# A change to a kernel

A Trainium2 kernel in raw Bass. Each change is traced through the code before it is run; then its result is given, and at the end why.

## The inputs

From the reference program:

~~~python
D_MODEL = 1024
BATCH = 1
SEQ = 1024
DEPTH = 1
CHUNK = 64
HEAD_DIM = 64
PLE_DIM = 256
EPS = 1e-6
A_HEADS = 8
A_KV_HEADS = 2
A_GROUP = A_HEADS // A_KV_HEADS
A_WINDOW = 128
A_BAND_CHUNKS = A_WINDOW // CHUNK
A_WIDTH = A_HEADS * HEAD_DIM
A_QKV = (A_HEADS + 2 * A_KV_HEADS) * HEAD_DIM
B_HEADS = 16
B_HEAD_DIM = 64
B_WIDTH = B_HEADS * B_HEAD_DIM
B_GROUPS = 2
B_STATE = 128
B_CONV = 4
B_XBC = B_WIDTH + 2 * B_GROUPS * B_STATE
B_IN = B_WIDTH + B_XBC + B_HEADS
C_HEADS = 8
C_WIDTH = C_HEADS * HEAD_DIM
C_LEFT_CHUNKS = 8
C_BAND_CHUNKS = C_LEFT_CHUNKS + 1
C_REL_FUTURE = CHUNK - 1
C_REL_PAST = 256
C_REL_SIZE = C_REL_FUTURE + C_REL_PAST + 1
C_QKV = 3 * C_WIDTH
MIX_WIDTH = A_WIDTH + B_WIDTH + C_WIDTH
IN_WIDTH = A_QKV + B_IN + C_QKV
PEER_HEADS = 8
PEER_KEYS = 128
PEER_EXPERTS = PEER_KEYS * PEER_KEYS
PEER_KEY_DIM = 256
PEER_TOPK = 16
PEER_TOKEN_BLOCK = 128
kernel_name = "hybrid_stream_swa_ssd_chunkrel_peer"
~~~

The reference program's inputs, by name, type and shape:

~~~text
x: float32 [1, 1024, 1024]
p: float32 [1, 1, 1024, 256]
mix_norm: float32 [1, 1024]
w_in: float32 [1, 1024, 4880]
a_q_norm: float32 [1, 64]
a_k_norm: float32 [1, 64]
a_sinks: float32 [1, 8]
a_out_norm: float32 [1, 512]
b_conv_w: float32 [1, 4, 1536]
b_conv_b: float32 [1, 1536]
b_dt_bias: float32 [1, 16]
b_a_log: float32 [1, 16]
b_d: float32 [1, 16]
b_out_norm: float32 [1, 1024]
c_q_norm: float32 [1, 64]
c_k_norm: float32 [1, 64]
c_rel_bias: float32 [1, 8, 320]
c_out_norm: float32 [1, 512]
w_out: float32 [1, 2048, 1024]
ffn_norm: float32 [1, 1024]
peer_w_query: float32 [1, 1024, 2048]
peer_sub_keys: float32 [1, 8, 2, 128, 128]
peer_u: float32 [1, 16384, 1024]
peer_v: float32 [1, 16384, 1024]
ple_norm: float32 [1, 1024]
ple_w_gate: float32 [1, 1024, 1024]
ple_w_proj: float32 [1, 256, 1024]
~~~

## The kernel

This version passes the check below. Parts that the changes do not touch are left out, as marked.

~~~python
from contextlib import ExitStack
import numpy as np
import concourse.bass as bass
from concourse import mybir
F32 = mybir.dt.float32
U32 = mybir.dt.uint32
ALU = mybir.AluOpType
ACT = mybir.ActivationFunctionType
AX = mybir.AxisListType
P = 128
SEQ, D = 1024, 1024
TILES = SEQ // P
DCH = D // P
CHUNK, HD = 64, 64
EPS = 1e-6
NEG = -1e30
A_HEADS, A_KV = 8, 2
A_WIDTH, A_QKV = 512, 768
A_PAIRS = A_HEADS // 2
B_WIDTH, B_HEADS, B_GROUPS, B_CONV = 1024, 16, 2, 4
B_HALF = B_WIDTH // B_GROUPS
B_XBC = 1536
XCH = B_XBC // P
# ... lines 24 to 32 left out
GT = 2
GROUPS = TILES // GT
NG = GT * P
RW, UNIT, WCH = 3, 512, 4
RU, RV, Q = 7, 9, 4
STEPS = P // Q
MORE_U, MORE_V = 4, 4
KEPT = 2
GROW_U, GROW_V = 742, 702
# ... lines 42 to 48 left out
LAST = TILES - 1
QUERY_UNITS = 4
LATER = dict(PE=0, ACT=0, DVE=0, SP=0)
# ... lines 52 to 58 stand in the diff
        self.eng, self.sem, self.n = eng, sem, 0
    def link(self, ins):
        self.n += 1
        ins.then_inc(self.sem, 1)
        self.eng.wait_ge(self.sem, self.n)
def blend(*lists):
    at = [((i + 0.5) / len(steps), n, i) for n, steps in enumerate(lists) for i in range(len(steps))]
# ... lines 66 to 68 left out
def tiles_of(g):
    return range(g * GT, g * GT + GT)
# ... lines 71 to 76 left out
    for n, (_, t) in enumerate(c_items(g, half)):
# ... lines 78 to 98 left out
def projected_steps(g):
    turn = lambda kind: [("c_turn", t, kind) for t in tiles_of(g)]
# ... lines 101 to 112 left out
    for half in range(2):
# ... lines 114 to 116 left out
        for u, parts in enumerate(units):
# ... lines 118 to 135 left out
def scan_steps(t):
    halves = lambda kind: [(kind, t, c) for c in range(B_GROUPS)]
# ... lines 138 to 147 left out
def own_o(t, *parts):
    steps = [("o1", t, c, part) for c, part in parts or o_order(t // GT)[6 if t >= GT else 2:]]
    if t >= GT:
        return steps
    return [st for step in steps for st in [step] + [("o_add", *step[1:3])] * (step[3] == 3)]
def query_steps(g, units):
    out = []
# ... lines 155 to 161 stand in the diff
            out = out[:-2] + [("n1", g + 1)] + out[-2:]
        if u == QUERY_UNITS - 1 and g + 1 < GROUPS:
            out = out[:-2] + [("n1_r", g + 1)] + out[-2:]
        out += [(st, t, u) for st in ("q_t", "q_s") for t in tiles_of(g)]
    return out
def front_steps(g):
    out = [] if g else [("n1", g), ("n1_r", g)]
    out += [("n1_t", t, half) for t in tiles_of(g) for half in range(2)]
# ... lines 170 to 176 left out
    first, second = (scan_steps(t) for t in tiles_of(g))
    gates = [("z_gate", t) for t in tiles_of(g)]
    turned = [[("y_t", "b", t, half) for half in range(2)] for t in tiles_of(g)]
    mixed = [("y_t", which, t, 0) for which in "ac" for t in tiles_of(g)]
    if g == 0:
        beside = blend([[step] for step in c[2:]], [silu + z[1:2], first[:1] + z[2:3]])
# ... lines 183 to 194 stand in the diff
def turned_norm(t):
    return [("n2_t", t, half) for half in range(2)]
def first_tile():
# ... lines 198 to 211 stand in the diff
def norm_no(t):
    return t if t < GT else GT - 1 + t // GT
PACE = dict(n1=0.2, n1_r=0.2, n1_t=1.2, p=4.7, a_k=0.7, a_turn=1.2, c_turn=1.2, a_s=0.9, a_t=1.2, a_v=0.9, c_s=1.2, c_u=1.2, c_v=0.9, x=3.7,
            dt=1.8, cs=0.4, z=4.7, zh=4.7, y_n=9.0, b_seg=1.4, b_turn=1.2, b_cb=1.0, b_off=4.0, b_diag=3.5, b_state=0.6, y_t=1.2, b_n=12.0, o=4.7, n2=4.0, o1=1.8, p1=1.8,
            n2_t=1.2, q_t=1.2, q_s=1.2)
# ... lines 217 to 247 left out
    return step[0] not in ("g_in", "g_p", "g_ple")
# ... lines 249 to 257 left out
def beside_slots():
# ... lines 259 to 263 left out
        for step in steps:
            put(n, step)
    for i, step in enumerate(late):
        put(18 + 8 * i // len(late), step)
    for g, (begin, end) in zip(range(1, GROUPS), FRONT_SPANS):
        steps = front_steps(g) + query_steps(g, range(QUERY_UNITS))
        cost = np.cumsum([PACE.get(st[0], 0.2) for st in steps])
        n, first, last = begin, slot_time(begin), slot_time(end)
        for step, c in zip(steps, cost):
# ... lines 273 to 280 left out
        for i, step in enumerate(gate_steps(t)):
            put(n + (4 if n < SEQ else 6) * i, step)
    for i, step in enumerate(step for step in gate_steps(LAST) if not needs_sum(step)):
        put(SLOTS - 24 + 4 * i, step)
    return todo
def whole_program(later):
    out, todo = before_slots(), beside_slots()
    for n in range(SLOTS):
# ... lines 289 to 295 stand in the diff
        return [n - early]
    return [n - BEHIND] if n >= BEHIND + RV else []
# ... lines 298 to 300 left out
class BankPlan:
    def __init__(self):
        self.filled, self.copied, self.banks, self.used = {}, {}, {}, {}
        self.last, self.held, self.turn = {}, {}, 0
    def take(self, key, pool, width, copies, counted=True, hold=False):
        free = [b for b in pool if b not in self.held.values()]
        places = [(b,) for b in free] if width == 1 else [(b, b + 1) for b in free if b % 2 == 0 and b + 1 in free]
        place = min(places, key=lambda banks: (max(self.used.get(b, -1) for b in banks), banks))
        name = "b" + "".join(str(b) for b in place)
        waits = sorted({self.last[b] for b in place if b in self.last})
        begin = self.copied.get(name, 0)
        self.banks[key] = Bank(name, self.filled.get(name, 0), waits, begin, begin + copies)
        self.filled[name] = self.filled.get(name, 0) + counted
        self.copied[name] = begin + copies
        self.turn += 1
        for b in place:
            self.last[b] = (name, begin + copies)
            self.used[b] = self.turn
            if hold:
                self.held[key, b] = b
# ... lines 321 to 324 left out
def plan_banks():
    plan = BankPlan()
    copies_of = dict(akv=3, aq=2, ck=2, cq=2, cv=1)
    singles = dict(n1_t=1, a_k=GT, a_turn=1, c_turn=1, a_t=1, c_u=1, x=3, z=1, dt=1, b_turn=2, b_cb=2, b_off=1, b_diag=1,
# ... lines 329 to 334 left out
    for n, step in order:
# ... lines 336 to 374 left out
        elif kind in ("a_s", "c_s"):
# ... lines 376 to 386 left out
        elif kind == "c_o":
            plan.release(("c_out", at[0], at[1]))
        elif kind in ("g_mm", "g_ple") and at[1] == 0:
# ... lines 390 to 396 stand in the diff
            at_un = sorted({plan.last[b] for b in (6, 7) if b in plan.last})
    return plan, at_acc, at_un
# ... lines 399 to 404 left out
class Trunk:
    def __init__(self, nc, ctx, io):
# ... lines 407 to 409 left out
        plan, self.acc_before, self.un_before = plan_banks()
# ... lines 411 to 416 left out
        self.ps = ctx.enter_context(nc.psum_tensor("ps", [P, 8, 512], F32))
# ... lines 418 to 421 left out
        HB = GT * B_HEADS
        self.ident = sb("ident", [P, P])
        self.tri = sb("tri", [P, P])
# ... lines 425 to 431 stand in the diff
        self.hist = sb("hist", [P, XCH, B_CONV - 1])
        self.dist = sb("dist", [P, 2 * P])
# ... lines 434 to 437 left out
        self.gain_row = sb("gain_row", [P, D])
        self.front = sb("front", [P, 26118])
# ... lines 440 to 460 left out
        self.uT = cut(6144, 2048).rearrange("p (c n) -> p c n", n=NG)
# ... lines 462 to 464 left out
        in_yT = lambda at, n: cut(8192 + at, n)
        arena = lambda at, n: cut(18432 + at, n)
        self.x_in = in_yT(2048, 2048).rearrange("p (b n) -> p b n", n=D)
        self.a_logits = in_yT(0, 1024).rearrange("p (b s n) -> p b s n", b=2, s=2)
        self.pT_a = in_yT(1024, 1024).rearrange("p (b k n) -> p b k n", b=2, n=P)
        self.a_bias = in_yT(2048, 2048).rearrange("p (h n) -> p h n", n=2 * P)
        self.c_logits = in_yT(0, 1280).rearrange("p (b n) -> p b n", n=C_KEYS)
        self.pT_c = in_yT(1280, 1024).rearrange("p (b k n) -> p b k n", b=2, n=P)
        self.c_bias = in_yT(2304, 1280).rearrange("p (b n) -> p b n", n=C_KEYS)
        self.q = in_yT(0, 1024).rearrange("p (b n) -> p b n", n=UNIT)
        self.seg = in_yT(1024, 2048).rearrange("p (h l) -> p h l", l=P)
        self.xdt = cut(6144, 1024)
        self.xend = cut(7168, 1024)
        self.qT_a = arena(0, 1024).rearrange("p (a n) -> p a n", n=NG)
        self.third_logits = arena(0, C_KEYS)
        self.qT_c = arena(1024, 1024).rearrange("p (a n) -> p a n", n=NG)
# ... lines 481 to 488 left out
        self.raw = arena(7168, 518).rearrange("p (b n) -> p b n", n=NG + B_CONV - 1)
        self.junk = arena(7168, 512)
        self.y_b = arena(2048, 2048).rearrange("p (t n) -> p t n", n=B_WIDTH)
        self.bnat = arena(7168, 256)
        self.cbm = arena(7424, 256)
        self.skT = arena(0, 2048).rearrange("p (h k) -> p h k", k=PK)
        self.un = arena(2048, 2048).rearrange("p (t n) -> p t n", n=D)
        self.h = arena(4096, 2048).rearrange("p (t n) -> p t n", n=D)
        self.qT = arena(6144, 1024).rearrange("p (b n) -> p b n", n=UNIT)
        self.head_row = in_yT(0, REL_SIZE)[0:C_HEADS]
        self.ext = in_yT(320, C_NEAR + P)[0:C_HEADS]
        self.neg = in_yT(1216, 512)
        self.wg = cut(0, 8192).rearrange("p (c n) -> p c n", n=D)
# ... lines 502 to 514 left out
        self.rs = sb("rs", [P, TILES])
# ... lines 516 to 527 left out
        self.halves = sb("halves", [P, 2, TOPK])
# ... lines 529 to 540 left out
        self.after = dram("after", (SEQ, D))
# ... lines 542 to 565 left out
        self.filled = {p: sem(f"filled_{p}") for p in used}
        self.copied = {p: sem(f"copied_{p}") for p in used}
# ... lines 568 to 575 left out
        (self.consts_in, self.row_in, self.tile_here, self.tile_held, self.h_out, self.scores_taken, self.consts_made, self.a_dist, self.ext_made,
         self.ext_out, self.skew_out, self.skew_cut, self.far_made, self.a_bias_full, self.sub_here, self.rows_ready,
         self.qk_ready, self.sink_turned, self.zeroed, self.steps_made, self.row_gain_in, self.act_link, self.dve_link, self.w_free, self.n1_root,
         self.n1_rs, self.xn_full, self.sq_sum, self.rooted, self.hn_full, self.a_p_full, self.se_full, self.se_exp,
# ... lines 580 to 586 stand in the diff
            "consts_in row_in tile_here tile_held h_out scores_taken consts_made a_dist ext_made "
            "ext_out skew_out skew_cut far_made a_bias_full sub_here rows_ready "
            "qk_ready sink_turned zeroed steps_made row_gain_in act_link dve_link w_free n1_root "
            "n1_rs xn_full sq_sum rooted hn_full a_p_full se_full se_exp "
# ... lines 591 to 597 stand in the diff
    def const_parts(self):
        at, parts = 0, []
        for n in CONSTS.values():
            parts.append(self.consts[:, at:at + n])
            at += n
        return parts
    def u_slot(self, n):
        if n < GROW_U:
            return self.u_ring[:, n % RU, :], self.u_in[n % RU], n // RU * 16 + 16
        turn, slot = divmod(n - GROW_U, RU + MORE_U)
# ... lines 608 to 610 left out
    def h_of(self, t):
        return self.tile_io[:, t, :] if t < GT else self.h[:, t % GT, :]
# ... lines 613 to 631 left out
    def v_slot(self, n):
        if n < GROW_V:
            return self.v_ring[:, n % RV, :], self.v_in[n % RV], n // RV * 16 + 16
        turn, slot = divmod(n - GROW_V, RV + MORE_V)
# ... lines 636 to 638 left out
def sync_program(nc, sp, k, io):
    x = io["x"][0]
    rows = lambda ap, t: ap[t * P:(t + 1) * P, :]
    pitch = C_NEAR + P
    every = k.c_bias_all.rearrange("q (h m) -> q h m", h=C_HEADS)
    def filled(key):
        b = k.bank[key]
        sp.wait_ge(k.filled[b.place], b.n + 1)
    def copied(key):
        b = k.bank[key]
        sp.wait_ge(k.copied[b.place], b.done)
# ... lines 650 to 685 left out
    def repeat_bias_rows():
        sp.wait_ge(k.ext_out, 32)
        sp.dma_start(k.skew.rearrange("h (q m) -> h q m", q=P), k.ext_rows.unsqueeze(1).broadcast_to([C_HEADS, P, pitch])).then_inc(k.skew_out, 16)
# ... lines 689 to 694 left out
    def before_out(g):
# ... lines 696 to 699 left out
        for lt in range(GT):
            sp.dma_start(k.h_of(g * GT + lt), rows(x, g * GT + lt)).then_inc(k.h_in[lt], 16)
        if g == 0:
            sp.dma_start(k.gain_row[:], io["ffn_norm"][0].partition_broadcast(P)).then_inc(k.row_gain_in, 16)
# ... lines 704 to 710 stand in the diff
                filled(("o", g, 1, lt))
            for t in tiles_of(g + 1):
# ... lines 713 to 717 left out
    def stream_in(t):
# ... lines 719 to 723 left out
        sp.dma_start(k.tile_io[:, t % 2, :], rows(k.stream, t)).then_inc(k.tile_here, 16)
    def gate_weights():
        for lt in range(GT):
# ... lines 727 to 729 left out
    def gate_tile(t):
        if t:
            filled(("g_p", t - 1))
        sp.dma_start(k.p_tok, rows(io["p"][0, 0], t)).then_inc(k.p_in, 16)
        if t < LAST - KEPT:
# ... lines 735 to 737 left out
            sp.dma_start(k.hg[:, t % 2, :], rows(k.after, t)).then_inc(k.hg_in[t % 2], 16)
# ... lines 739 to 743 left out
        for half in range(2):
# ... lines 745 to 747 left out
    for step in whole_program(LATER["SP"]):
# ... lines 749 to 800 left out
        for turn in k.block_end.get(step, ()):
# ... lines 802 to 808 left out
    fill.link(nc.gpsimd.affine_select(out=k.ident[:], in_=k.ident[:], compare_op=ALU.not_equal, fill=1.0, base=0,
                                      pattern=[[-1, P]], channel_multiplier=1))
    fill.link(nc.gpsimd.memset(k.tri[:], 1.0))
    fill.link(nc.gpsimd.affine_select(out=k.tri[:], in_=k.tri[:], compare_op=ALU.is_ge, fill=0.0, base=0,
                                      pattern=[[1, P]], channel_multiplier=-1))
# ... lines 814 to 825 left out
        for lt in range(GT):
# ... lines 827 to 838 left out
        row, here, _ = k.u_slot(n)
# ... lines 840 to 851 left out
        row, here, _ = k.v_slot(n)
# ... lines 853 to 860 left out
def scalar_program(nc, act, k):
    chain = Chain(act, k.act_link)
    act_fn = nc.scalar.activation
    def filled(key):
        b = k.bank[key]
        act.wait_ge(k.filled[b.place], b.n + 1)
        return b, k.place[b.place], k.copied[b.place]
    def copied(key):
        b = k.bank[key]
        act.wait_ge(k.copied[b.place], b.done)
    def root(mean, width):
        return act_fn(mean, mean, ACT.Sqrt, bias=k.eps[:, 0:1], scale=1.0 / width)
# ... lines 873 to 878 left out
        for lt in range(GT):
# ... lines 880 to 883 left out
    def n1_scale(g):
        for lt in range(GT):
            act.wait_ge(k.n1_rs, GT * g + lt + 1)
            act_fn(k.xn[:, lt, :], k.x_in[:, lt, :], ACT.Copy, scale=k.ms[:, lt:lt + 1]).then_inc(k.xn_full, 1)
    def a_bias(g):
# ... lines 889 to 891 left out
        for i in range(A_HEADS):
            slope = float(np.float32(2.0 ** (-8.0 * (i + 1) / A_HEADS)))
            act_fn(k.a_bias[:, i, :], k.dist[:], ACT.Copy, scale=slope).then_inc(k.a_bias_full, 1)
    def squares(g, unit, lt, src, n, copied_):
# ... lines 896 to 898 left out
        act_fn(k.sq[:, o % 2, 0:n], src, ACT.Square).then_inc(copied_, 1)
    def project(g, unit, half):
        if half == 0:
            return
        for lt, t in enumerate(tiles_of(g)):
            _, ps, copied_ = filled(("p", g, unit, lt))
            if unit == "akv":
                squares(g, unit, lt, ps[:, 0:P], P, copied_)
                act_fn(k.kn_a[:, lt, :], ps[:, 0:P], ACT.Copy).then_inc(copied_, 1)
                act_fn(k.v_a[:, t % 3, :], ps[:, P:2 * P], ACT.Copy).then_inc(copied_, 1)
            elif unit == "aq":
                squares(g, unit, lt, ps, UNIT, copied_)
                act_fn(k.qn_a[:, lt].rearrange("p a s d -> p s a d"), ps.rearrange("p (s a d) -> p s a d", s=2, d=HD),
                       ACT.Copy).then_inc(copied_, 1)
            elif unit == "cv":
                act_fn(k.v_c[:, t % 6, :], ps, ACT.Copy).then_inc(copied_, 1)
            elif unit in ("ck", "cq"):
# ... lines 916 to 926 stand in the diff
        at, n = dict(a=(0, 20), ck=(20, 16), cq=(36, 16))[kind]
        root(k.hm[:, at:at + n], HD).then_inc(k.rooted, 1)
    def gains():
        act.wait_ge(k.qk_ready, 2)
    def a_k(g):
        if g == 0:
            gains()
        _, ps, copied_ = filled(("a_k", g))
        for lt, t in enumerate(tiles_of(g)):
            act_fn(k.kT_a[:, t % 3, :], ps[:, lt * P:(lt + 1) * P], ACT.Copy, scale=k.qk_gain[:, 1:2]).then_inc(copied_, 1)
    def a_turn(t):
        _, ps, copied_ = filled(("a_turn", t))
        lt = t % GT
        act_fn(k.qT_a[:, :, lt * P:(lt + 1) * P], ps.rearrange("p (a n) -> p a n", n=P), ACT.Copy, scale=k.qk_gain[:, 0:1]).then_inc(copied_, 1)
    def c_turn(t, kind):
        _, ps, copied_ = filled(("c_turn", t, kind))
        lt = t % GT
        dst, gain = ((k.kT_c[:, :, t % 6, :], k.qk_gain[:, 3:4]) if kind == "ck" else
                     (k.qT_c[:, :, lt * P:(lt + 1) * P], k.qk_gain[:, 2:3]))
        act_fn(dst, ps.rearrange("p (a n) -> p a n", n=P), ACT.Copy, scale=gain).then_inc(copied_, 1)
    def a_s(t, p):
        o, lt = t * A_PAIRS + p, t % GT
        n = min(t + 1, 2) * P
        copied(("a_s", t, p))
        for side in range(2):
            i = p + 4 * side
            part = k.a_logits[:, o % 2, side, 0:n]
            act_fn(part, part, ACT.Exp, bias=k.a_neg[:, lt, i:i + 1], scale=-1.0, accum_out=k.a_sum[:, lt, i:i + 1]).then_inc(k.a_p_full, 1)
    def copy_turned(key, no, n):
        _, ps, copied_ = filled(key)
        act_fn((k.pT_a if key[0] == "a_t" else k.pT_c)[:, no % 2, 0:n, :], ps[:, 0:n * P].rearrange("p (k n) -> p k n", n=P), ACT.Copy).then_inc(copied_, 1)
    def a_sinks(t):
        act.wait_ge(k.se_full, t + 1)
        part = k.a_sink[:, t % GT, :]
        act_fn(part, part, ACT.Exp, scale=-1.0).then_inc(k.se_exp, 1)
    def c_s(g, half, n):
        i, t = c_items(g, half)[n]
        o, lt = (g * 2 + half) * 8 + n, t % GT
        copied(("c_s", g, half, n))
        part = k.c_logits_of(o)[:, 0:len(c_keys(t)) * P]
        act_fn(part, part, ACT.Exp, bias=k.c_neg[:, lt, i:i + 1], scale=-1.0, accum_out=k.c_sum[:, lt, i:i + 1]).then_inc(k.c_p_full, 1)
    def x_copy(g, c):
        _, ps, copied_ = filled(("x", g, c))
# ... lines 970 to 993 left out
        b, ps, copied_ = filled(("cs", g))
# ... lines 995 to 1003 left out
        _, ps, copied_ = filled(("z", t, u))
        act_fn(k.z_of(t // GT)[:, t % GT, u * UNIT:(u + 1) * UNIT], ps, ACT.Copy).then_inc(copied_, 1)
    def y_n(g):
# ... lines 1007 to 1010 left out
        parts = [y[:, lt, :] for y in (k.y_a, k.y_c) for lt in range(GT)]
        for i, part in enumerate(parts):
# ... lines 1013 to 1015 left out
        for i, part in enumerate(parts):
            act_fn(part, part, ACT.Copy, scale=k.ms[:, 2 + i:3 + i]).then_inc(k.yn_full, 1)
    def b_seg_part(t, i):
        g, lt = divmod(t, GT)
        b, ps, copied_ = filled(("b_seg", t, i))
# ... lines 1021 to 1035 left out
        lt, seg = t % GT, k.seg_of(t)
# ... lines 1037 to 1041 left out
        act_fn(seg, seg, ACT.Exp, scale=-1.0).then_inc(k.seg_exp, 1)
# ... lines 1043 to 1047 left out
    def b_turn(t, c):
        b, ps, copied_ = filled(("b_turn", t, c))
        copied(("y_t", "b", t - GT, 1))
        act.wait_ge(copied_, b.begin + 1)
        scale_heads(k.y_b[:, t % GT, c * B_HALF:(c + 1) * B_HALF], ps, k.rows[:, 2, :], c * 8).then_inc(copied_, 1)
    def b_off(t, c):
        _, ps, copied_ = filled(("b_off", t, c))
        scale_heads(k.xend[:, c * B_HALF:(c + 1) * B_HALF], ps, k.from_start, t % GT * B_HEADS + c * 8).then_inc(copied_, 1)
    def b_cb(t):
        b, ps, copied_ = filled(("b_cb", t))
        act.wait_ge(copied_, b.begin + 1)
        act_fn(k.bnat, ps[:, 0:2 * P], ACT.Copy).then_inc(copied_, 1)
    def z_silu(g):
# ... lines 1061 to 1063 left out
        act_fn(k.z_of(g), k.z_of(g), ACT.Silu).then_inc(k.z_full, 1)
    def b_n(t, n):
        act.wait_ge(k.gated, t + n)
        if t >= GT:
            act.wait_ge(k.bn_full, t)
        at = 6 + t % GT
# ... lines 1070 to 1074 left out
        for i in range(n):
            y = k.y_b[:, t % GT + i, :]
            act_fn(y, y, ACT.Copy, scale=k.ms[:, at + i:at + i + 1]).then_inc(k.bn_full, 1)
    def n2(t, n):
        g = t // GT
        for lt in range(t % GT, t % GT + n):
            copied(("o", g, 1, lt))
        for i in range(t, t + n):
            chain.link(act_fn(k.un[:, i % GT, :], k.h_of(i), ACT.Square, accum_out=k.rs[:, i:i + 1]))
        root(k.rs[:, t:t + n], D).then_inc(k.n2_root, 1)
    def hold(t):
# ... lines 1086 to 1095 stand in the diff
    def q_s(t, u):
        _, ps, copied_ = filled(("q_s", t, u))
        if t >= 2:
            act.wait_ge(k.scores_taken, (t - 2) * PH + 2 * u + 2)
        act_fn(k.scores[:, t % 2, 2 * u:2 * u + 2, :], ps.rearrange("p (h n) -> p h n", h=2), ACT.Copy).then_inc(copied_, 1)
    def g_exp(kk):
# ... lines 1102 to 1104 left out
        act_fn(k.gexp[:], k.best[:], ACT.Exp, bias=k.negbest[:, 0:1], accum_out=k.gsum[:, 0:1]).then_inc(k.gexp_full, 1)
    def gelu(m):
        act.wait_ge(k.u_free, (m + 1) * PART)
        part = k.dots[:, m // PARTS % 2, m % PARTS * PART:(m % PARTS + 1) * PART]
        act_fn(part, part, ACT.Gelu).then_inc(k.gelu_full, 1)
    def w_turn(m):
        _, ps, copied_ = filled(("w_turn", m))
        act_fn(k.wT[:], ps[:, 0:PART], ACT.Copy).then_inc(copied_, 1)
    def rows_of_values(m):
        _, ps, copied_ = filled(("rows", m))
# ... lines 1115 to 1117 left out
        act_fn(k.idx_v[:, m % 2, :], ps[:, 0:PART], ACT.Copy).then_inc(copied_, 1)
    def copy_scaled(key, dst, gains):
        _, ps, copied_ = filled(key)
        for c in range(4):
            act_fn(dst[:, c, :], ps[:, c * P:(c + 1) * P], ACT.Copy, scale=gains[:, c:c + 1]).then_inc(copied_, 1)
# ... lines 1123 to 1128 stand in the diff
    def g_t(t, half):
        four = slice(4 * half, 4 * half + 4)
        copy_scaled(("g_t", t, half), k.fT[:, four, :], k.ple_gain[:, four])
    spread = k.spread[:, 32:].rearrange("k (b c q m) -> k b c q m", b=2, c=EDGE, q=Q)
    def spread_weights(b):
# ... lines 1134 to 1138 left out
        for s in range(Q):
            own = slice(s * PART, (s + 1) * PART)
            src = k.wT[own, :].rearrange("k (q c) -> k c q", q=Q)[:, b % 2 * EDGE:(b % 2 + 1) * EDGE, :]
            act_fn(spread[own, b % 2, :, :, s], src, ACT.Copy).then_inc(k.spread_full, 1)
    def g_root(t):
# ... lines 1144 to 1151 left out
        chain.link(act_fn(k.g_square, k.sum_of(t), ACT.Square, accum_out=k.g_ms[:, 0:1]))
        root(k.g_ms[:, 0:1], D).then_inc(k.g_root, 1)
    def g_p(t):
        _, ps, copied_ = filled(("g_p", t))
        act_fn(k.p_T, ps[:, 0:PLE].rearrange("p (c n) -> p c n", n=P), ACT.Copy).then_inc(copied_, 1)
    def g_sig(t):
        b, ps, copied_ = filled(("g_mm", t))
# ... lines 1159 to 1164 left out
        for half in range(2):
# ... lines 1166 to 1168 left out
    for step in whole_program(LATER["ACT"]):
# ... lines 1170 to 1223 left out
            z_silu(*at)
        elif kind == "b_n":
# ... lines 1226 to 1232 stand in the diff
        elif kind == "q_t":
            q_t(*at)
        elif kind == "q_s":
# ... lines 1236 to 1258 left out
def vector_program(nc, dve, k):
    chain = Chain(dve, k.dve_link)
    tt, ts, stt = nc.vector.tensor_tensor, nc.vector.tensor_scalar, nc.vector.scalar_tensor_tensor
# ... lines 1262 to 1265 left out
    def filled(key):
        b = k.bank[key]
        dve.wait_ge(k.filled[b.place], b.n + 1)
        return b, k.place[b.place], k.copied[b.place]
    def copied(key):
        b = k.bank[key]
        dve.wait_ge(k.copied[b.place], b.done)
# ... lines 1273 to 1297 left out
    def n1_t(t, half):
        if t == 0 and half == 0:
            dve.wait_ge(k.consts_in, 16)
        _, ps, copied_ = filled(("n1_t", t, half))
        lt = t % GT
# ... lines 1303 to 1305 left out
        for lt in range(GT):
# ... lines 1307 to 1311 left out
    def head_roots(g, kind):
        dve.wait_ge(k.rooted, k.root_no["root", g, kind] + 1)
        at, n = dict(a=(0, 20), ck=(20, 16), cq=(36, 16))[kind]
        chain.link(nc.vector.reciprocal(k.hm[:, at:at + n], k.hm[:, at:at + n]))
        for lt in range(GT):
            if kind == "a":
# ... lines 1318 to 1322 left out
                scale = k.hm[:, lt * 10:lt * 10 + 8].rearrange("p (s a) -> p s a", s=2).unsqueeze(3).broadcast_to([P, 2, 4, HD])
# ... lines 1324 to 1328 left out
    def a_s(t, p):
        _, ps, copied_ = filled(("a_s", t, p))
        o, (g, lt) = t * A_PAIRS + p, divmod(t, GT)
# ... lines 1332 to 1337 left out
        for side in range(2):
            i = p + 4 * side
            nc.vector.tensor_tensor_reduce(
                out=k.a_logits[:, o % 2, side, 0:n], in0=ps[:, side * 512:side * 512 + n], in1=k.a_bias[:, i, 2 * P - n:],
                scale=1.0, scalar=k.sink[:, i:i + 1], op0=ALU.add, op1=ALU.min, accum_out=k.a_neg[:, lt, i:i + 1]).then_inc(copied_, 1)
    def a_sinks(t):
        lt = t % GT
# ... lines 1345 to 1348 left out
        lt = t % GT
# ... lines 1350 to 1363 left out
        _, ps, copied_ = filled(("c_s", g, half, no))
# ... lines 1365 to 1367 left out
        o, lt, n = (g * 2 + half) * 8 + no, t % GT, len(c_keys(t)) * P
# ... lines 1369 to 1378 left out
        for lt in range(GT):
# ... lines 1380 to 1392 left out
        _, ps, copied_ = filled(("dt", g))
# ... lines 1394 to 1410 left out
        b, ps, copied_ = filled(("cs", g))
# ... lines 1412 to 1415 left out
        at = t % GT * B_HEADS + c * 8
        return spread_heads(table[:, at:at + 8], 8)
    def b_turn(t, c):
        _, ps, copied_ = filled(("b_turn", t, c))
# ... lines 1420 to 1424 left out
        _, ps, copied_ = filled(("b_cb", t))
        tt(heads(k.cbm, P), heads(ps[:, 2 * P:4 * P], P), k.tri[:].unsqueeze(1).broadcast_to([P, B_GROUPS, P]), ALU.mult).then_inc(copied_, 1)
    def b_off(t, c):
        g, o = t // GT, t * B_GROUPS + c
        b, ps, copied_ = filled(("b_off", t, c))
# ... lines 1430 to 1438 left out
        part = k.seg_of(t)[:, c * 8:c * 8 + 8, :]
        tt(part, part, k.cbm[:, c * P:(c + 1) * P].unsqueeze(1).broadcast_to([P, 8, P]), ALU.mult).then_inc(k.m_full, 1)
# ... lines 1441 to 1443 left out
        tt(y, y, k.xend[:, cols], ALU.add).then_inc(k.off_added, 1)
        dve.wait_ge(k.off_added, o + 1)
        tt(heads(k.xend[:, cols]), heads(k.xdt[:, cols]), of_heads(k.to_end, t, c), ALU.mult).then_inc(k.xend_full, 1)
    def b_diag(t, c):
        _, ps, copied_ = filled(("b_diag", t, c))
        y = k.y_b[:, t % GT, c * B_HALF:(c + 1) * B_HALF]
        tt(y, ps, y, ALU.add).then_inc(copied_, 1)
    def b_state(t, c):
        _, ps, copied_ = filled(("b_state", t, c))
        dve.wait_ge(k.state_full, t * B_GROUPS + c + 1)
        part = k.state[:, c * B_HALF:(c + 1) * B_HALF]
        tt(part, ps, part, ALU.add).then_inc(copied_, 1)
    def z_gate(t):
        dve.wait_ge(k.z_full, t // GT + 1)
# ... lines 1458 to 1460 left out
        tt(y, y, k.z_of(t // GT)[:, t % GT, :], ALU.mult).then_inc(k.gated, 1)
    def y_t(which, t, half):
        _, ps, copied_ = filled(("y_t", which, t, half))
        lt = t % GT
        at = dict(a=0, b=4 + 4 * half, c=12)[which]
        tt(k.yT[:, at:at + 4, lt * P:(lt + 1) * P], ps.rearrange("p (c n) -> p c n", n=P),
           k.out_gain[:, at:at + 4].unsqueeze(2).broadcast_to([P, 4, P]), ALU.mult).then_inc(copied_, 1)
    def o_half(g, c, lt):
        _, ps, copied_ = filled(("o", g, c, lt))
        dve.wait_ge(k.h_in[lt], 16 * (g + 1))
# ... lines 1471 to 1483 stand in the diff
        chain.link(nc.vector.match_replace(scratch, vals[:, 0:8], src, -3e38))
        chain.link(nc.vector.max(vals[:, 8:16], scratch))
        return nc.vector.max_index(idx[:, 8:16], vals[:, 8:16], scratch)
    def top(kk, step):
# ... lines 1488 to 1518 left out
        else:
# ... lines 1520 to 1527 left out
            ts(k.negbest[:], k.best[:, 0:1], -1.0, None, ALU.mult).then_inc(k.best_full, 1)
    def g_norm(kk):
        dve.wait_ge(k.gexp_full, kk + 1)
        chain.link(nc.vector.reciprocal(k.gsum[:], k.gsum[:]))
        at = kk % PH * TOPK
        ts(k.gates[:, kk // PH % 2, at:at + TOPK], k.gexp[:], k.gsum[:, 0:1], None, ALU.mult).then_inc(k.gates_full, 1)
    def keep_un(t):
        if through_hbm(t):
            dve.wait_ge(k.tile_here, t // GT * 16)
        elif t >= GT:
            dve.wait_ge(k.tile_held, t // GT)
# ... lines 1539 to 1546 stand in the diff
        row, here, count = k.u_slot(n)
        dve.wait_ge(here, count)
        if j == 0:
            dve.wait_ge(k.un_kept, t + 1)
        nc.vector.tensor_tensor_reduce(out=row, in0=row, in1=k.un_ps, scale=1.0, scalar=0.0, op0=ALU.mult, op1=ALU.add,
                                       accum_out=k.dots[:, t % 2, j:j + 1]).then_inc(k.u_free, 1)
    def weigh(m):
# ... lines 1554 to 1558 left out
        t, part = m // PARTS, slice(m % PARTS * PART, (m % PARTS + 1) * PART)
        tt(k.weights[:, part], k.dots[:, t % 2, part], k.gates[:, t % 2, part], ALU.mult).then_inc(k.weights_full, 1)
    def add_values(t):
        dve.wait_ge(k.v_free, (t + 1) * STEPS)
        dve.wait_ge(k.un_kept, t + 1)
# ... lines 1564 to 1568 left out
        if t < LAST:
            place = k.sum_of(t) if t >= LAST - KEPT else k.tile_io[:, t % 2, :]
            tt(place, k.acc_ps, k.tile_io[:, t % 2, :], ALU.add).then_inc(k.sum_full, 1)
            return
        dve.wait_ge(k.stored, 16 * LAST)
        for half in range(2):
            cols = half_of(half)
            tt(k.hg[:, LAST % 2, cols], k.acc_ps[:, cols], k.tile_io[:, LAST % 2, cols], ALU.add).then_inc(k.sum_full, 1)
    def g_t(t, half):
        _, ps, copied_ = filled(("g_t", t, half))
# ... lines 1579 to 1581 left out
        b, ps, copied_ = filled(("g_ple", t))
# ... lines 1583 to 1595 left out
    for step in whole_program(LATER["DVE"]):
# ... lines 1597 to 1650 left out
        elif kind == "y_t" and not by_scalar("y_t", at[1]):
            y_t(*at)
        elif kind == "o_add":
            t, c = at
# ... lines 1655 to 1660 stand in the diff
            g_norm(*at)
        elif kind == "un":
# ... lines 1663 to 1675 left out
def tensor_program(nc, pe, k):
    mm, turn = nc.tensor.matmul, nc.tensor.transpose
    ident = k.ident[:]
# ... lines 1679 to 1687 left out
    def copied(key):
        b = k.bank[key]
        pe.wait_ge(k.copied[b.place], b.done)
# ... lines 1691 to 1700 left out
    def n1_t(t, half):
        pe.wait_ge(k.xn_full, t + 1)
        ps, filled = open_(("n1_t", t, half))
# ... lines 1704 to 1707 left out
    def project(g, unit, half):
# ... lines 1709 to 1723 left out
        for lt, t in enumerate(tiles_of(g)):
# ... lines 1725 to 1728 left out
                last.then_inc(filled, 1)
        if half == 0:
# ... lines 1731 to 1739 stand in the diff
        for c in range(WCH):
            last = mm(ps, k.uT[:, half * WCH + c, cols(t)], w[:, c, :], start=(half == 0 and c == 0), stop=(half == 1 and c == WCH - 1))
# ... lines 1742 to 1747 left out
        ps, filled = open_(("a_k", g))
        for lt in range(GT):
# ... lines 1750 to 1754 left out
        ps, filled = open_(("a_turn", t))
# ... lines 1756 to 1760 left out
        ps, filled = open_(("c_turn", t, kind))
# ... lines 1762 to 1770 left out
        ps, filled = open_(("a_s", t, p))
# ... lines 1772 to 1797 left out
    def y_t(which, t, half):
# ... lines 1799 to 1818 left out
    def c_u(g, half, u):
        parts, items = c_units(g, half)[u], c_items(g, half)
        first = (g * 2 + half) * 8
# ... lines 1822 to 1827 left out
    def c_v(g, half, u):
        parts, items = c_units(g, half)[u], c_items(g, half)
# ... lines 1830 to 1934 left out
    def own_part(t, c, part):
# ... lines 1936 to 1941 left out
        if part == 3:
            last.then_inc(filled, 1)
# ... lines 1944 to 1954 stand in the diff
        ps, filled = open_(("q_t", t, u))
        for j in range(4):
            last = turn(ps[:, j * P:(j + 1) * P], k.q[:, t % GT, j * P:(j + 1) * P], ident)
# ... lines 1958 to 2003 left out
    def g_t(t, half):
# ... lines 2005 to 2136 left out
def weight_blocks(w_in, w_out, w_query):
    rows = WCH * P
    z0, x0, c0 = A_QKV, A_QKV + B_WIDTH, A_QKV + B_IN
    laid = lambda w: w.reshape(-1, P, w.shape[1]).transpose(1, 0, 2).reshape(P, -1)
    halves = lambda w, at: [laid(w[half * rows:(half + 1) * rows, at:at + UNIT]) for half in range(2)]
    blocks = [laid(w_in[:, A_WIDTH:A_QKV])]
# ... lines 2143 to 2151 left out
    return np.ascontiguousarray(np.stack(blocks)), laid(w_in[:, x0 + B_XBC:x0 + B_XBC + B_HEADS])
def constants(of, dt_weights):
    by_channel = lambda a: a.reshape(-1, P).T
# ... lines 2155 to 2161 stand in the diff
def kernel(**inputs):
    import concourse.bacc as bacc
# ... lines 2164 to 2166 left out
    of = lambda name: np.asarray(inputs[name])[0]
# ... lines 2168 to 2175 left out
~~~

## The check

Each version is built for the chip and then run in the instruction-level simulator with its race detector on. The run must end, and the outputs must be finite and agree with the reference within bounds. A version can fail by a data race, a semaphore race, a deadlock, NaN or inf, wrong values, a read of memory that it has not written, or a refusal by the build. The simulator fills memory that was never written with NaN and refuses most reads of bytes that still belong to an earlier tile. The race detector takes semaphore waits and drains, with what follows from them, as order. Queue order serves between TensorE's matmuls and transposes, except in the row-tile case below; on another engine it does not order a compute instruction's write after an earlier compute instruction's read, whatever the distance. It also counts as data races, when nothing orders them, two engines on one PSUM bank and 32-partition quadrant, reads included; two matmuls from different row tiles of one tiling mode into one bank and quadrant; and two Pool instructions in which different Q7 cores both read or both write the same 16 partitions, the cores being counted from each operand's start partition. A wait on an engine's compute instruction covers its earlier compute instructions. Most reads of SBUF or PSUM bytes last written under another tensor's name are refused, padding included.

## Change 1, to the kernel above

~~~diff
--- before.py
+++ after.py
@@ -52,7 +52,7 @@
 PROJECTED = ("aq", "ck", "cq", "cv")
 U_AKV, U_P, U_X, U_Z, U_O, U_Q, UNITS = 0, 1, 9, 15, 19, 27, 35
 KEPT_BLOCKS = (U_O + 4, U_O + 5, U_O + 6, U_O + 7, U_Q + 1)
-CONSTS = dict(mix_gain=DCH, out_gain=16, ple_gain=DCH, qk_gain=4, sink=A_HEADS, rows=3 * B_HEADS, taps=XCH * B_CONV, conv_bias=XCH,
+CONSTS = dict(mix_gain=DCH, ffn_gain=DCH, out_gain=16, ple_gain=DCH, qk_gain=4, sink=A_HEADS, rows=3 * B_HEADS, taps=XCH * B_CONV, conv_bias=XCH,
               dt_weights=DCH * B_HEADS)
 class Chain:
     def __init__(self, eng, sem):
@@ -155,7 +155,8 @@
     for u in units:
         if g and u == 0:
             first, second = ([("p1", t, u, half) for half in range(2)] for t in tiles_of(g))
-            out += turned_norm(g * GT) + first[:1] + [("o_add", g * GT + 1, 1), ("n2", g * GT + 1, 1)] + turned_norm(g * GT + 1) + second[:1] + [("hold", g * GT)] + first[1:] + second[1:]
+            even, odd = tiles_of(g)
+            out += first[:1] + [("n2_t", even, 1), ("n2", even, 1), ("o_add", odd, 1)] + second[:1] + [("n2_t", odd, 1), ("hold", even), ("n2", odd, 1)] + first[1:] + second[1:]
         else:
             out += project(g, f"q{u}")
         if u == QUERY_UNITS - 2 and g + 1 < GROUPS:
@@ -183,12 +184,13 @@
         out += bias + c[:2] + z[:1] + [step for steps in beside for step in steps] + [("y_n", g)] + z[3:] + mixed
         out += first[1:4] + second[:1] + first[4:6] + o[:1] + first[6:] + [("z_silu", g)] + gates[:1]
         out += second[1:4] + [("b_n", 0, 1)] + second[4:6] + o[1:2] + second[6:] + gates[1:] + [("b_n", 1, 1)]
-        out += turned[0] + own_o(0) + [("n2", 0, 1)]
+        blocks, halves = own_o(0), turned_norm(0)
+        out += turned[0] + blocks[:6] + halves[:1] + blocks[6:]
     else:
         out += silu + bias + c + [("y_n", g)] + z + first[:SEG_PARTS] + mixed + first[SEG_PARTS:] + second + [("z_silu", g)] + gates + [("b_n", g * GT, GT)]
         out += o[:2] + turned[0] + turned[1] + o[2:5] + [("o_add", t, 0) for t in tiles_of(g)] + o[5:]
         first, second = (own_o(t) for t in tiles_of(g))
-        out += first + second[:1] + [("o_add", g * GT, 1), ("n2", g * GT, 1)] + second[1:]
+        out += first + [("n2_t", t, 0) for t in tiles_of(g)] + second[:1] + [("o_add", g * GT, 1)] + second[1:]
     return out
 def query_of(t, u):
     return [("p1", t, u, half) for half in range(2)], [("q_t", t, u), ("q_s", t, u)]
@@ -198,14 +200,14 @@
     first, first_keys = query_of(0, 0)
     second, second_keys = query_of(0, 1)
     tops = [[("top", k, i) for i in range(6)] for k in range(2)]
-    out = [("y_t", "b", 1, half) for half in range(2)] + own_o(1, (1, 0)) + turned_norm(0)
-    out += first + [("un", 0)] + first_keys + tops[0] + [("g_exp", 0)] + tops[1] + [("g_norm", 0)]
+    out = first[:1] + turned_norm(0)[1:] + [("n2", 0, 1)] + [("y_t", "b", 1, half) for half in range(2)]
+    out += first[1:] + [("un", 0)] + own_o(1, (1, 0)) + first_keys + tops[0] + [("g_exp", 0)] + tops[1] + [("g_norm", 0)]
     out += own_o(1, (1, 1), (0, 2)) + second[:1] + own_o(1, (0, 3)) + second[1:]
     return out + second_keys[:1] + own_o(1, (1, 2)) + second_keys[1:] + [("g_exp", 1)]
 def second_tile():
     first, first_keys = query_of(1, 0)
     second, second_keys = query_of(1, 1)
-    return [own_o(1, (1, 3)), [("n2", 1, 1)] + turned_norm(1) + first, first_keys[:1] + second[:1] + first_keys[1:],
+    return [own_o(1, (1, 3)), turned_norm(1) + [("n2", 1, 1)] + first, first_keys[:1] + second[:1] + first_keys[1:],
             second[1:], second_keys]
 def through_hbm(t):
     return t >= GT and t % GT > 0
@@ -289,7 +291,7 @@
         out += slot_steps(n) + todo.get(n - later, [])
     return out + last_steps()
 def by_scalar(kind, t):
-    return t < LAST if kind == "g_t" else t >= GT
+    return t < LAST if kind == "g_t" else t >= (1 if kind == "n2_t" else GT)
 def v_rows(n):
     early = BEHIND - RV
     if early <= n < BEHIND:
@@ -390,7 +392,7 @@
             plan.take((kind, at[0]), pool, 2, 1, hold=(kind == "g_ple" and at[0] == LAST))
         elif kind in singles:
             t = at[1] if kind == "y_t" else at[0]
-            plan.take(step, pool, 1, 4 if kind in ("n1_t", "y_t", "g_t") and by_scalar(kind, t) else singles[kind])
+            plan.take(step, pool, 1, 4 if kind in ("n1_t", "y_t", "n2_t", "g_t") and by_scalar(kind, t) else singles[kind])
         if n < BEHIND:
             at_acc = sorted({plan.last[b] for b in (4, 5) if b in plan.last})
         if n < 0:
@@ -425,7 +427,7 @@
         self.ones = sb("ones", [P, P])
         self.eps = sb("eps", [P, 1])
         self.consts = sb("consts", [P, sum(CONSTS.values())])
-        self.mix_gain, self.out_gain, self.ple_gain, self.qk_gain, self.sink, rows, taps, self.conv_bias, wdt = self.const_parts()
+        self.mix_gain, self.ffn_gain, self.out_gain, self.ple_gain, self.qk_gain, self.sink, rows, taps, self.conv_bias, wdt = self.const_parts()
         self.rows = rows.rearrange("p (j h) -> p j h", h=B_HEADS)
         self.taps = taps.rearrange("p (c j) -> p c j", j=B_CONV)
         self.wdt = wdt.rearrange("p (c n) -> p c n", n=B_HEADS)
@@ -580,7 +582,7 @@
          self.pv_done, self.c_p_full, self.yn_root, self.yn_rs, self.yn_full, self.bn_root, self.bn_rs, self.bn_full,
          self.raw_full, self.conv_full, self.silu_full, self.dt_soft, self.dt_exp, self.dt_done, self.dtA_full, self.tables_full,
          self.cs_out, self.seg0_in, self.seg1_in, self.seg_exp, self.seg_rel, self.m_full, self.xend_full, self.off_added, self.state_full,
-         self.z_full, self.gated, self.n2_root, self.n2_rs, self.un_full, self.un_kept,
+         self.z_full, self.gated, self.n2_root, self.n2_rs, self.un_kept,
          self.idx_full, self.best_full, self.gexp_full, self.gates_full, self.u_free, self.v_free, self.gelu_full, self.weights_full,
          self.spread_full, self.sum_full, self.after_out, self.wg_in, self.p_in, self.g_root, self.g_rs, self.g_done,
          self.stored) = (sem(name) for name in (
@@ -591,7 +593,7 @@
             "pv_done c_p_full yn_root yn_rs yn_full bn_root bn_rs bn_full "
             "raw_full conv_full silu_full dt_soft dt_exp dt_done dtA_full tables_full "
             "cs_out seg0_in seg1_in seg_exp seg_rel m_full xend_full off_added state_full "
-            "z_full gated n2_root n2_rs un_full un_kept "
+            "z_full gated n2_root n2_rs un_kept "
             "idx_full best_full gexp_full gates_full u_free v_free gelu_full weights_full "
             "spread_full sum_full after_out wg_in p_in g_root g_rs g_done "
             "stored").split())
@@ -704,7 +706,8 @@
         sp.dma_start(k.skT.rearrange("p h k -> p (h k)"), io["keys_turned"]).then_inc(k.sub_here, 16)
     def keep_tiles(g):
         for t in filter(through_hbm, tiles_of(g)):
-            sp.wait_ge(k.un_full, t + 1)
+            for c in range(2):
+                copied(("o", g, c, t % GT))
             sp.dma_start(rows(k.stream, t), k.h_of(t)).then_inc(k.h_out, 16)
         if g + 1 < GROUPS:
             for lt in range(GT):
@@ -916,11 +919,14 @@
                 squares(g, unit, lt, ps, UNIT, copied_)
                 act_fn(k.cn[:, "kq".index(unit[1]), lt, :], ps, ACT.Copy).then_inc(copied_, 1)
             else:
-                act_fn(k.q[:, lt, :], ps, ACT.Copy).then_inc(copied_, 1)
+                scaled_query(t, ps, copied_)
+    def scaled_query(t, ps, copied_):
+        act.wait_ge(k.n2_rs, t + 1)
+        act_fn(k.q[:, t % GT, :], ps, ACT.Copy, scale=k.rs[:, t:t + 1]).then_inc(copied_, 1)
     def first_query(t, u, half):
         if half:
             _, ps, copied_ = filled(("p", t // GT, f"q{u}", t % GT))
-            act_fn(k.q[:, t % GT, :], ps, ACT.Copy).then_inc(copied_, 1)
+            scaled_query(t, ps, copied_)
     def head_roots(g, kind):
         last = k.sq_no[g, "aq" if kind == "a" else kind, GT - 1]
         act.wait_ge(k.sq_sum, last + 1)
@@ -1086,10 +1092,6 @@
         copied(("o", t // GT, 1, 0))
         act.wait_ge(k.after_out, 16 * (t - 1))
         act_fn(k.tile_io[:, t % 2, :], k.h_of(t), ACT.Copy).then_inc(k.tile_held, 1)
-    def n2_t(t, half):
-        _, ps, copied_ = filled(("n2_t", t, half))
-        lt = t % GT
-        act_fn(k.uT[:, 4 * half:4 * half + 4, lt * P:(lt + 1) * P], ps.rearrange("p (c n) -> p c n", n=P), ACT.Copy).then_inc(copied_, 1)
     def q_t(t, u):
         _, ps, copied_ = filled(("q_t", t, u))
         act_fn(k.qT[:, t % GT, :], ps, ACT.Copy).then_inc(copied_, 1)
@@ -1123,6 +1125,9 @@
     def n1_t(t, half):
         four = slice(4 * half, 4 * half + 4)
         copy_scaled(("n1_t", t, half), k.uT[:, four, t % GT * P:(t % GT + 1) * P], k.mix_gain[:, four])
+    def n2_t(t, half):
+        four = slice(4 * half, 4 * half + 4)
+        copy_scaled(("n2_t", t, half), k.uT[:, four, t % GT * P:(t % GT + 1) * P], k.ffn_gain[:, four])
     def y_t(which, t, half):
         at = dict(a=0, b=4 + 4 * half, c=12)[which]
         copy_scaled(("y_t", which, t, half), k.yT[:, at:at + 4, t % GT * P:(t % GT + 1) * P], k.out_gain[:, at:at + 4])
@@ -1226,7 +1231,7 @@
             b_n(*at)
         elif kind == "n2":
             n2(*at)
-        elif kind == "n2_t":
+        elif kind == "n2_t" and by_scalar("n2_t", at[0]):
             n2_t(*at)
         elif kind == "hold":
             hold(*at)
@@ -1471,13 +1476,12 @@
         h = k.h_of(g * GT + lt)[:, c * UNIT:(c + 1) * UNIT]
         tt(h, ps, h, ALU.add).then_inc(copied_, 1)
     def n2(t, n):
-        g = t // GT
-        if t == 0:
-            dve.wait_ge(k.row_gain_in, 16)
         inverse(k.n2_root, t + 1, k.rs[:, t:t + n], k.n2_rs)
-        dve.wait_ge(k.n2_rs, t + 1)
-        for lt in range(t % GT, t % GT + n):
-            stt(k.un[:, lt, :], k.h_of(g * GT + lt), k.rs[:, g * GT + lt:g * GT + lt + 1], k.gain_row[:], ALU.mult, ALU.mult).then_inc(k.un_full, 1)
+    def n2_t(t, half):
+        _, ps, copied_ = filled(("n2_t", t, half))
+        lt, four = t % GT, slice(4 * half, 4 * half + 4)
+        tt(k.uT[:, four, lt * P:(lt + 1) * P], ps.rearrange("p (c n) -> p c n", n=P),
+           k.ffn_gain[:, four].unsqueeze(2).broadcast_to([P, 4, P]), ALU.mult).then_inc(copied_, 1)
     def sixteen_best(vals, idx, src, scratch):
         chain.link(nc.vector.max(vals[:, 0:8], src))
         chain.link(nc.vector.max_index(idx[:, 0:8], vals[:, 0:8], src))
@@ -1539,8 +1543,10 @@
         if t:
             dve.wait_ge(k.u_free, t * KK)
         else:
+            dve.wait_ge(k.row_gain_in, 16)
             for place, count in k.un_before:
                 dve.wait_ge(k.copied[place], count)
+        dve.wait_ge(k.n2_rs, t + 1)
         stt(k.un_ps, k.tile_io[:, t % 2, :], k.rs[:, t:t + 1], k.gain_row[:], ALU.mult, ALU.mult).then_inc(k.un_kept, 1)
     def dot(n):
         t, j = divmod(n, KK)
@@ -1655,6 +1661,8 @@
             o_half(t // GT, c, t % GT)
         elif kind == "n2":
             n2(*at)
+        elif kind == "n2_t" and not by_scalar("n2_t", at[0]):
+            n2_t(*at)
         elif kind == "top":
             top(*at)
         elif kind == "g_norm":
@@ -1731,9 +1739,8 @@
             last.then_inc(k.w_free, 1)
     def first_query(t, u, half):
         w = block(t // GT, U_Q + 2 * u + half)
+        copied(("n2_t", t, half))
         if half == 0:
-            for part in range(2):
-                copied(("n2_t", t, part))
             ps, filled = open_(("p", t // GT, f"q{u}", t % GT))
         else:
             ps, filled = again(("p", t // GT, f"q{u}", t % GT))
@@ -1944,11 +1951,11 @@
         elif frees_block("o1", t, c, part):
             last.then_inc(k.w_free, 1)
     def n2_t(t, half):
-        pe.wait_ge(k.un_full, t + 1)
+        copied(("o", t // GT, half, t % GT))
         ps, filled = open_(("n2_t", t, half))
         for c in range(4):
             at = (4 * half + c) * P
-            last = turn(ps[:, c * P:(c + 1) * P], k.un[:, t % GT, at:at + P], ident)
+            last = turn(ps[:, c * P:(c + 1) * P], k.h_of(t)[:, at:at + P], ident)
         last.then_inc(filled, 1)
     def q_t(t, u):
         copied(("p", t // GT, f"q{u}", t % GT))
@@ -2155,7 +2162,7 @@
     repeated = lambda a: np.repeat(a.reshape(1, -1), P, axis=0)
     twice = lambda a: np.concatenate([a, a]).reshape(P, 1)
     taps = of("b_conv_w").reshape(B_CONV, XCH, P).transpose(2, 1, 0).reshape(P, -1)
-    parts = [by_channel(of("mix_norm"))] + [by_channel(of(name)) for name in ("a_out_norm", "b_out_norm", "c_out_norm", "ple_norm")]
+    parts = [by_channel(of("mix_norm")), by_channel(of("ffn_norm"))] + [by_channel(of(name)) for name in ("a_out_norm", "b_out_norm", "c_out_norm", "ple_norm")]
     parts += [twice(of(name)) for name in ("a_q_norm", "a_k_norm", "c_q_norm", "c_k_norm")] + [repeated(of("a_sinks"))]
     parts += [repeated(of(name)) for name in ("b_dt_bias", "b_a_log", "b_d")] + [taps, by_channel(of("b_conv_b")), dt_weights]
     return np.ascontiguousarray(np.concatenate(parts, axis=1))
~~~

### Trace

1. The diff, in order.
- `CONSTS` gains `ffn_gain=DCH` (8 fp32 columns).
- `query_steps`: for g>=1 the order becomes p1, second-half n2_t, n2, o_add(odd, 1).
- `front_steps`: n2_t half 0 moves ahead of n2, and n2(0) leaves group 0's front.
- `first_tile`, `second_tile`: n2_t moves before n2; own_o(1, (1, 0)) moves after `("un", 0)`.
- `by_scalar`: n2_t of t>=1 goes to ScalarE, t=0 to VectorE; `plan.take` reserves 4 copies or 1.
- `un_full` is removed; `keep_tiles` waits on both "o" copies.
- Query copies gain `scale=k.rs` and a wait on `n2_rs`.
- VectorE `n2` loses the write of `k.un` and the gain wait; `keep_un` gains both waits.
- `first_query` waits per half; PE `n2_t` transposes `h_of(t)`.
- `constants` adds `ffn_norm`.

2. Constants. Old order of parts: mix, a/b/c out, ple, qk. The new list puts `by_channel(of("ffn_norm"))` second, as `CONSTS` does, and the unpacking in `Trunk` has `self.ffn_gain` second. `by_channel` of 1024 values gives [128, 8], column c holding channels 128c..128c+127, which matches transposed chunks. Growth is 32 bytes a partition. The layout closes.

3. Arithmetic. Before: un = h*rs*gain, transposed, times W. Now uT = gain*h turned, and `scaled_query` multiplies the product by `rs[t]` per token, tokens being partitions of `ps`. Since rs depends on the token only, the products are equal up to fp32 rounding. `keep_un` still builds `un_ps` with both factors. Values close.

4. Counts on n2_t. For t=0 the VectorE `n2_t` increments once (`tt(...).then_inc(copied_, 1)`). For t>=1 `copy_scaled` loops c in 0..3 and increments 4 times. The plan uses the same `by_scalar(kind, at[0])`, and both dispatchers use it with opposite sense. Exactly one engine copies each key. PE `first_query(t, u, 0)` waits on half 0 and half 1 waits on half 1; uT chunks 0..3 and 4..7 respectively. Closed.

5. Does PE read h before its add? `copied(("o", t // GT, half, t % GT))` precedes the transposes; o_half writes columns 512*c..512*c+511 and n2_t half reads 512*half onward. Half 0 needs only add 0, half 1 only add 1. The addition covers the inbound DMA through `h_in`. Closed.

6. Group 0 order. `first_tile` names tile 1's parts as (1,0),(1,1),(0,2),(0,3),(1,2),(1,3). With that order own_o(0) is four o1, o_add(0,0), o1(1,2), o1(1,3), o_add(0,1). `blocks[:6]` ends after o1(1,2), so n2_t(0,0) follows o_add(0,0). Then p1(0,0,0), n2_t(0,1), n2(0), y_t of tile 1, p1(0,0,1). The definition of `o_order` is left out; this is its printed trace.

7. uT overlays xdt (6144) and xend (7168). n2_t(0,0) by VectorE writes there: are tile 1's scan reads over? Its `filled` wait on the PE transpose covers PE's earlier b_diag and b_state. VectorE's own read of xdt, the multiply into xend, raises `xend_full`, which PE's b_state needs (its wait is in left-out lines); VectorE then waits b_state's `filled` before adding to the state. So an order exists beyond queue order.

8. rs and un. All n are 1, so n2_root and n2_rs rise once per tile in order 0,1,...,7. `keep_un(t)` waits `n2_rs >= t+1`, and that reciprocal comes after o_add on VectorE, covering tile_io for t=0 and 1. `gain_row` is read only after `row_gain_in >= 16`. ScalarE's Square scratch `k.un` overlays y_b: n2(0) writes y_b[:, 0], after o(0,1,0) was copied, hence after tile 0's y_t; y_t of tile 1 reads y_b[:, 1]. Closed.

9. Removed un_full. SP now copies h out after both adds; the DMA only reads h, so simultaneous PE and ScalarE reads do no harm. Later overwriters of arena 4096..6143: compute writers follow a `filled` of later PE work, and VectorE has waited n2_root, so Square's read is done. SP's next h load stands behind left-out waits in `before_out`, a whole front later. For t<2, tile_io is rewritten by add_values after v_free from PE.

10. Bank cycles, g>=1. The order is p1(even), n2_t(even,1), n2(even), o_add(odd,1). If n2_t(even,1) were given o(odd,1)'s bank, PE would wait for o_add(odd), VectorE would wait before it on n2_root, and ScalarE's n2 stands behind its n2_t copy: a cycle. Does the plan allow it? With o(.,0) open from `o[:2]`, four y_t takes follow, so an unheld o bank would be reused under PE's own accumulation; o must be held. Where it is released is left out; c_o releases at the copying step, and o_add is the like step. No printed line yields the cycle.

11. p takes. Between p1(even,0) and its second half the takes were n2_t, n2_t, p; now n2_t, p, n2_t: three again. In group 0 there are three (n2_t, two y_t), in a wider pool. The un(0) step now stands before o(0,1,1) is opened; the pool choice after it is left out.

12. Hold now precedes n2(odd) on ScalarE, so VectorE's n2(odd) follows `after_out >= 16*(t-1)`. That store concerns tile t-2, whose other ScalarE work already had to precede hold. An add_values(t-2) slotted behind n2(odd) would close a loop; the slots are left out.

13. Weighing. Values, counts and visible overlaps close. The riskiest new access is PE's transpose of `k.h_of(t)`, closed by `copied(("o", t // GT, half, t % GT))`. What remains is a possible deadlock through bank choice or hold order, resting on unseen lines. The forecast is a pass.

Verdict before the run: it passes the check (chance of passing: 71 in 100).

### Result

The version failed with a data race.

~~~text
RaceCondition: Single-core race (core 0)
WRITE(front) without proper synchronization with prior op READ(front) which is PE instruction #566, but this WRITE is only synchronized with PE instructions through #565.
Prior Instruction I-20425 :  PE Matmult wait:S[copied_b0]>=18 out=[dt.float32@ps_set:[[4096, 128], [1, 512]]] in=[dt.float32@front_set:[[26118, 128], [1, 512]], dt.float32@front_set+8320:[[26118, 128], [1, 128]]] start_tensor_calc=True stop_tensor_calc=False tile_size=(128, 128) tile_position=(0, 0) 
Current Instruction I-9196 : ACT Activation wait:S[n2_rs]>=1 out=[dt.float32@front_set+8192:[[26118, 128], [1, 512]]] in=[dt.float32@ps_set+2560:[[4096, 128], [1, 512]], 0, dt.float32@rs_set:[[8, 128], [1, 1]], 0] func=ActivationFunctionType.Copy  update:S[copied_b5]++1
Prior Instruction Traceback:
  File
~~~

## Trying a fix

The message sets ScalarE's write of `front` 8192 to 8703 against PE matmul #566's read of 8320 to 8447; ScalarE has only PE through #565. `q` starts at `in_yT(0, 1024)`, so the write is `scaled_query` for tile 0. The read is chunk 0 of `yT`, tile 1's columns: part 0 of `own_o(1, (1, 0))`, opening bank 0. The traceback is cut. Change 1 moved that block behind `first[1:]` and `("un", 0)`, so the query's `filled` no longer follows it. A repair must put the block before `first[1:]` on PE. Ahead of `first[:1]` is preferred: the weight blocks return to the passing order, and no bank is taken between the query's halves beyond those already there. Tile 1's other remaining parts start at chunk 4, beyond `q`.

~~~diff
--- before.py
+++ after.py
@@ -201,6 +201,6 @@
     second, second_keys = query_of(0, 1)
     tops = [[("top", k, i) for i in range(6)] for k in range(2)]
-    out = first[:1] + turned_norm(0)[1:] + [("n2", 0, 1)] + [("y_t", "b", 1, half) for half in range(2)]
-    out += first[1:] + [("un", 0)] + own_o(1, (1, 0)) + first_keys + tops[0] + [("g_exp", 0)] + tops[1] + [("g_norm", 0)]
+    out = own_o(1, (1, 0)) + first[:1] + turned_norm(0)[1:] + [("n2", 0, 1)] + [("y_t", "b", 1, half) for half in range(2)]
+    out += first[1:] + [("un", 0)] + first_keys + tops[0] + [("g_exp", 0)] + tops[1] + [("g_norm", 0)]
     out += own_o(1, (1, 1), (0, 2)) + second[:1] + own_o(1, (0, 3)) + second[1:]
     return out + second_keys[:1] + own_o(1, (1, 2)) + second_keys[1:] + [("g_exp", 1)]
~~~

PE issues the part-0 reads before the query's second half, so the `filled` wait in `first_query` covers them. The block needs only tile 1's "a" chunks, turned earlier. The output bank is now held across `("un", 0)`; in the failing run the block opened bank 0, so `un_ps` likely does not meet it. Left-out bank and weight rules, and faults hidden later in groups 1 to 3, remain the risk. Chance of passing: 66 in 100.

The patched version passed the check.

The pass, in the simulator and not on a chip, bears out the read and the order given; the bank and the weight rules, guesses at left-out lines, stay unproven. That parts start "at chunk 4" also rests on the left-out `own_part`.

The patch cures the fault and gives up one part of the change: the block's place behind `("un", 0)`. "must put the block before" is false: a wait by that copy on the block's reads would order them too.

## Why change 1 failed

The rule is that a `filled` count orders ScalarE after the PE work up to the instruction that raises it, and after none issued later. Before the change the block stood ahead of `first`, so the query's count covered its reads.

The Trainium skill's big-picture page says that the engines run in parallel, with unsynced access a real hazard. A chip could therefore feed query values into tile 1's output projection (not run).

The trace in hindsight. Step 11 met the moved block and asked only about banks: "The un(0) step now stands before o(0,1,1) is opened". Step 6 likewise recited orders, with a slip: part (1,3) is named in `second_tile`, not in `first_tile`. Neither asked what bytes the block reads, and what ScalarE writes meanwhile. Step 7 tested the `uT` overlay and steps 8 and 9 the arena, but no step tested the `in_yT` views, although step 1 had listed the move.

The printed lines were enough to raise the question, though the definition of `k.yT` and the operands in `own_part` are left out: `in_yT = lambda at, n: cut(8192 + at, n)`, `self.q = in_yT(0, 1024)`, and `y_t`, whose `a=0` fills the first chunks of `k.yT`. `scaled_query` has no wait on this block, so its cover against the block's reads was the order of steps that the change altered.

Step 13's "visible overlaps close" was false: `k.q` over `k.yT` was open, and no step had looked at it. It therefore named the wrong riskiest access: the transposes of `k.h_of(t)` were guarded, while the query copy was not. Its deadlock worry was not what the run reported, and the patched version ran to its end.

To carry over. When a step list is reordered, take the bytes that each moved step reads or writes, under every view laid over them, and look for conflicting accesses on other engines that only the step's old place had ordered against it.
